# A change to a kernel

A Trainium2 kernel in raw Bass. Each change is traced through the code before it is run; then its result is given, and at the end why.

## The inputs

From the reference program:

~~~python
D_MODEL = 1024
BATCH = 1
SEQ = 256
DEPTH = 2
EPS = 1e-6
D_FF = -(-8 * D_MODEL // (3 * 256)) * 256
POOL_WINDOWS = (2, 4, 8, 16)
POOL_WIDTH = D_MODEL // 2
POOL_GROUP = POOL_WIDTH // len(POOL_WINDOWS)
HGRN_HEADS = 4
HGRN_DK = 128
HGRN_DV = (D_MODEL // 2) // HGRN_HEADS
HGRN_CHUNK = 64
HGRN_KW = HGRN_HEADS * HGRN_DK
HGRN_VW = HGRN_HEADS * HGRN_DV
HYB_IN = POOL_WIDTH + 2 * HGRN_KW + 2 * HGRN_VW
HYB_OUT = POOL_WIDTH + HGRN_VW
DIL_GROUPS = ((128, 1), (512, 4), (2048, 16))
ATT_HEADS_PER_GROUP = 8
ATT_HEAD_DIM = 64
ATT_GROUP_WIDTH = ATT_HEADS_PER_GROUP * ATT_HEAD_DIM
N_ATT_HEADS = len(DIL_GROUPS) * ATT_HEADS_PER_GROUP
ATT_QKV = 3 * len(DIL_GROUPS) * ATT_GROUP_WIDTH
ATT_OUT = ATT_GROUP_WIDTH
REL_BUCKETS = 32
REL_MAX_DIST = 2048
N_HYB = (DEPTH + 1) // 2
N_ATT = DEPTH // 2
HEAD_DIM = 128
BLOCK = 128
GRID_W = 64
NEG_INF = -1e30
RET_HEADS = D_MODEL // 256
RET_DK = 128
RET_DV = 256
RET_CHUNK = 128
RET_THETA = 10000.0
SWA_KV_HEADS = 2
def setup_inputs(seed=0):
    out = dict(first_inputs(seed))
    for name, value in second_inputs(seed + 1).items():
        if name != "x":
            out[name + "_2"] = value
    return out
def setup_inputs(seed=0):
    import zlib
    import numpy as np
    out = dict(_drawn_inputs(seed))
    spreads = {}
    factors = {'ret_norm_2': 4.264,
     'swa_q_norm_2': 8.0,
     'swa_k_norm_2': 8.0,
     'swa_sink_2': 8.0,
     'ax_q_norm_2': 8.0,
     'ax_k_norm_2': 8.0}
    for name, (base, spread) in spreads.items():
        noise = np.random.default_rng([zlib.crc32(name.encode()), seed]).standard_normal(out[name].shape)
        drawn = base * np.exp(spread * noise) if base else spread * noise
        out[name] = __import__('jax').numpy.asarray(drawn.astype(out[name].dtype))
    for name, factor in factors.items():
        out[name] = (out[name] * factor).astype(out[name].dtype)
    return out
~~~

## The kernel

This version passes the check below. Parts that the changes do not touch are left out, as marked.

~~~python
from contextlib import ExitStack
import concourse.bass as bass
from concourse import mybir
F32 = mybir.dt.float32
F32R = mybir.dt.float32r
ALU = mybir.AluOpType
ACT = mybir.ActivationFunctionType
AX = mybir.AxisListType.X
P = 128
S = 256
D = 1024
KD = D // P
# ... lines 13 to 18 left out
RAW = 6
HALF = 1024
# ... lines 21 to 24 left out
DIL_SCALE = DE ** -0.5
# ... lines 26 to 29 left out
FIRST, _n = {}, 0
ADA_FIRST = 8
EARLY = 3
for _name, _k in PHASES:
    FIRST[_name] = _n
# ... lines 35 to 62 left out
def program(nc, t):
    with ExitStack() as ctx:
        s = {name: ctx.enter_context(nc.semaphore(name)) for name in SEMS}
        raw_in = [s[f"raw_in{i}"] for i in range(RAW)]
# ... lines 67 to 70 left out
        ps = ctx.enter_context(nc.psum_tensor("ps", [P, 8, 512], F32))
        raw = sb(ctx, "raw", [P, RAW, 2 * HALF])
# ... lines 73 to 76 left out
        hhi = sb(ctx, "hhi", [P, KD, S], F32R)
        hlo = sb(ctx, "hlo", [P, KD, S], F32R)
        cols = sb(ctx, "cols", [P, NCOLS])
        ident = sb(ctx, "ident", [P, P])
        ones = sb(ctx, "ones", [P, P])
        scol = sb(ctx, "scol", [P, 8, KD])
        shcol = sb(ctx, "shcol", [P, 8, KD])
        sc = sb(ctx, "sc", [P, KD])
        stat = sb(ctx, "stat", [P, 16])
        small = sb(ctx, "small", [P, 6, 16])
        with ExitStack() as first:
            ada_ring = sb(first, "ada_ring", [P, 2, 4, 512])
            acc_a = sb(first, "acc_a", [P, 6 * 512])
            gg = sb(first, "gg", [P, 2, D])
            grow = sb(first, "grow", [P, D])
            with ExitStack() as r:
                xn1 = sb(r, "xn1", [P, 2, D])
# ... lines 94 to 104 left out
            with ExitStack() as r:
                f1 = sb(r, "f1", [P, 12, S])
                tok1 = sb(r, "tok1", [P, 2, 1024])
# ... lines 108 to 153 left out
        def flat(bank, n=2):
            return ps[:, bank:bank + n, :].rearrange("p a b -> p (a b)")
        def col(name, i=0, n=1):
            return cols[:, COLS[name] + i:COLS[name] + i + n]
        def bcast(ap, n):
            return ap.unsqueeze(1).to_broadcast([ap.shape[0], n, ap.shape[1]])
        def row_of(ap, n):
            return bass.AP(ap.tensor, ap.offset, [[0, P], [1, n]])
        SWA_CHUNKS = [24 * S] + [16 * S + 512 * i for i in range(4)]
# ... lines 163 to 168 stand in the diff
        def free_for(b):
            return b - 1 if b > 14 else b - 2
        SWA_SSQ_BANK = (0, 0, 1, 2, 2)
        def y_ready(eng, p, i):
            if i < 3:
                eng.wait_ge(s["y_bank"], 3 * p + i + 1)
            else:
                eng.wait_ge(s["pe_used"], Y_DONE[p])
# ... lines 177 to 179 left out
        def turned_ps(j, k):
            banks = TURN_BANKS[j]
            second = banks[k] in banks[:k]
            return ps[:, banks[k], second * S:(second + 1) * S]
        def bank_last(j, k):
            return max(i for i in range(KD) if TURN_BANKS[j][i] == TURN_BANKS[j][k])
        def h32_slot(j, k):
            return xn_of(j)[1][:, (k // 2) % 2, (k % 2) * S:(k % 2 + 1) * S]
# ... lines 188 to 192 left out
        def next_halves(j):
            H0 = Y_DONE[j - 1]
            return H0 + 2, H0 + 3
# ... lines 196 to 205 stand in the diff
        def dl_tile1(hd):
            return flat(3 + 3 * hd)[:, 0:768]
        def dl_tile0(hd):
# ... lines 209 to 232 left out
        def src_cols(w, col0, kh):
            return w[kh * 512:(kh + 1) * 512, bass.ds(col0, 512)].rearrange("(k p) n -> p k n", p=P), 4
# ... lines 235 to 240 left out
        HYB = [("A", 0, 0), ("B", 1024, 4), ("B", 512, 0), ("A", 1536, 512), ("B", 2048, 8)]
        QKV_B = [("B", 0, 0), ("B", 512, 4), ("B", 1024, 8)]
        QKV_A = [("A", 3072, 0), ("A", 3584, 512), ("A", 4096, 1024)]
        EVEN = [("M", 4096, (24, 1024)), ("B", 3072, 16), ("B", 3584, 20), ("A", 1024, 0), ("A", 1536, 512),
                ("B", 0, 0), ("B", 512, 4), ("B", 2048, 8), ("B", 2560, 12)]
        ODD = [("M", 1024, (8, 0)), ("B", 0, 0), ("B", 512, 4)]
# ... lines 247 to 261 stand in the diff
                for b, (_, col0, _) in enumerate(blocks):
                    for kh in range(2):
                        load(n + 2 * b + kh, it, src_cols(w, col0 + step * it, kh))
            def swiglu(n, layer):
                wi, wo = ffn_in[layer], ffn_out[layer]
                load(n, 0, src_up(wi, 0))
                load(n + 1, 0, src_up(wi, FF))
                with sp.Fori(0, (NG1 - 1) // 2) as i:
# ... lines 270 to 274 left out
            def mlp(n, layer, iters):
                wi, wo = up2[layer], down2[layer]
                load(n, 0, src_up(wi, 0))
                with sp.Fori(0, iters) as i:
                    for j in range(3):
                        load(n + 1 + 2 * j, i, src_up(wi, (3 * i + j + 1) * GW))
                        load(n + 2 + 2 * j, i, src_down(wo, (3 * i + j) * GW))
                for g in range(3 * iters, NG2):
# ... lines 283 to 293 stand in the diff
            proj(FIRST["qkv"], t["att_w_qkv"][0], QKV_A)
            with sp.Fori(0, 2) as i:
                proj(FIRST["qkv"] + 6, t["att_w_qkv"][0], QKV_B, i, 1536)
            for c in range(2):
                load(FIRST["att_out"] + c, 0, src_down(t["att_w_out"][0], c * 2 * P))
            swiglu(FIRST["ffn1"], 1)
            proj(FIRST["even_in"], t["w_in_even_2"][0], EVEN)
# ... lines 301 to 307 left out
            for i in range(4):
                tt, c = i // 2, slice((i % 2) * 512, (i % 2 + 1) * 512)
                sp.wait_ge(s["x_ready"], 4 * 7 + i + 1)
                sp.dma_start(t["out"][0, tt * P:(tt + 1) * P, c], x[:, tt, c]).then_inc(s["out_done"], 16)
            sp.wait_ge(s["out_done"], 64)
        @block.gpsimd
        def _(pool):
            def ada_blocks(first, blocks):
                for i, (j, n) in enumerate(blocks):
                    b = first + i
                    for kh in range(2):
                        if b:
                            pool.wait_ge(s["ada_step"], 8 * (b - 1) + 4 * (kh + 1))
                        src, _ = src_cols(t["ada_w"][j // 2, j % 2], n, kh)
# ... lines 322 to 325 left out
            def gain_row(j):
                if j:
                    pool.wait_ge(s["gates_ready"], j)
                pool.dma_start(grow[:, :], row_of(t["norm_post"][j // 2, j % 2], D)).then_inc(s["grow_in"], 16)
            pool.memset(att1[:, :, :], 0.0).then_inc(s["att_zero"], 1)
            SHIFT_SCALE, GATE = [0, 512, 1024, 1536], [2048, 2560]
            pool.wait_ge(s["ada_used"], ADA_FIRST)
# ... lines 333 to 348 left out
            pool.wait_ge(s["hlo_ready"], 8 * 3)
# ... lines 350 to 356 left out
            pool.wait_ge(s["hlo_ready"], 8 * 5)
# ... lines 358 to 367 left out
            pool.wait_ge(s["hlo_ready"], 8 * 7)
# ... lines 369 to 371 left out
        def _(act):
            A = nc.scalar
            def split(H, it=0):
                if isinstance(it, int) and H >= HALVES:
                    return
                n, h = H // 2, H % 2
                if h == 0:
                    act.wait_ge(raw_in[slot(n)], in_count(n) + 16 * it)
                if H >= 4:
                    act.wait_ge(s["pe_used"], H - 3 + 12 * it)
                A.copy(whi[:, H % 4, :], raw[:, slot(n), h * HALF:(h + 1) * HALF]).then_inc(s["hi_ready"], 1)
            def evac(b, done, kind, dst, f, tok, it=0, per=0):
                act.wait_ge(s["pe_used"], done + 12 * it)
                pair = pair_of(b)
                if kind == "B":
                    out = f[:, bass.ds(dst + per * it, 4), :].rearrange("p a b -> p (a b)")
                    A.copy(out, flat(pair)).then_inc(s["proj_free"], 1)
                elif kind == "A":
                    A.copy(tok[:, :, dst:dst + 512], ps[:, pair:pair + 2, :]).then_inc(s["proj_free"], 1)
                else:
                    A.copy(f[:, dst[0]:dst[0] + 2, :].rearrange("p a b -> p (a b)"), ps[:, pair, :])
                    A.copy(tok[:, :, dst[1]:dst[1] + 256], ps[:, pair + 1, :].rearrange("p (a b) -> p a b", a=2)) \
                        .then_inc(s["proj_free"], 1)
            def proj(name, blocks, f, tok, at=0, it=0, per=0, last=None):
                for b, (kind, _, dst) in enumerate(blocks):
                    for q in range(4):
                        if b == last and q == 3:
                            evac(BLOCK0[name] + at + b, 2 * FIRST[name] + 4 * (at + b + 1), kind, dst, f, tok, it, per)
                        split(2 * (FIRST[name] + 2 * (at + b)) + 4 + q, it)
                    if b != last:
                        evac(BLOCK0[name] + at + b, 2 * FIRST[name] + 4 * (at + b + 1), kind, dst, f, tok, it, per)
# ... lines 403 to 405 left out
            def rsqrt(dst, src, scale, sem_ln, n_ln, sem_r):
                A.activation(dst, src, ACT.Ln, bias=eps[:, 0:1], scale=scale).then_inc(sem_ln, 1)
                act.wait_ge(sem_ln, n_ln)
                A.activation(dst, dst, ACT.Exp, scale=-0.5).then_inc(sem_r, 1)
# ... lines 410 to 419 left out
            def square_x(j, i):
                c = slice((i % 2) * 512, (i % 2 + 1) * 512)
                act.wait_ge(s["x_ready"], 4 * (j - 1) + i + 1) if j else act.wait_ge(s["x_in"], 16)
                A.activation(xn_of(j)[0][:, i // 2, c], x[:, i // 2, c], ACT.Square,
                             accum_out=stat[:, 4 + i:5 + i]).then_inc(s["ssq_x"], 1)
            def root(dst, half, total, sem_mean, n, sem_root):
                act.wait_ge(s[sem_mean], n)
                small_n[0] += 1
                A.activation(dst, half, ACT.Ln, bias=total, scale=1.0 / D).then_inc(s["act_step"], 1)
                act.wait_ge(s["act_step"], small_n[0])
                A.activation(dst, dst, ACT.Exp, scale=-0.5).then_inc(s[sem_root], 1)
# ... lines 431 to 434 left out
            def root_x(j, tt):
                act.wait_ge(s["ssq_x"], 4 * j + 2 * tt + 2)
                root(small[:, 5, 3 + tt:4 + tt], stat[:, 5 + 2 * tt:6 + 2 * tt], small[:, 5, 7 + tt:8 + tt],
                     "mean_x", 2 * j + tt + 1, "root_x")
            def norms(j):
                if j in (1, 2, 3, 4):
                    square_y(j - 1, 0)
                    square_y(j - 1, 1)
                    root_y(j - 1, 0)
                    square_y(j - 1, 2)
                    square_x(j, 0)
                    square_y(j - 1, 3)
                    root_y(j - 1, 1)
                else:
                    square_x(j, 0)
                square_x(j, 1)
                root_x(j, 0)
# ... lines 452 to 476 stand in the diff
                H0, G = 2 * n, NG1 * call
                def body(g, it=0, before=range(2), after=range(2, 6)):
                    early = isinstance(it, int) and g < 2
# ... lines 480 to 486 left out
                    A.copy(hidhi1[:, g % 2, :], hid1[:, g % 2, :]).then_inc(s["hhid_hi"], 1)
# ... lines 488 to 526 left out
            act.dma_start(vtab[:, :], t["vtab"]).then_inc(s["const_in"], 16)
            act.dma_start(voh[:, :], t["voh"]).then_inc(s["const_in"], 16)
            act.wait_ge(s["cols_in"], 16)
# ... lines 530 to 535 stand in the diff
                             scale=1.0 / DIL_SCALE).then_inc(s["vec_dil_c"], 1)
            act.wait_ge(s["vec_dil"], 4)
            A.copy(vrow[:, 3 * VLEN_DIL:], ps[0:8, 7, :]).then_inc(s["vec_dil_c"], 1)
            act.wait_ge(s["vec_dil_c"], 4)
# ... lines 540 to 562 stand in the diff
                                 scale=-1.0).then_inc(s["sig_ready"], 1)
                    act.wait_ge(s["sig_ready"], 1)
                    A.activation(fl[:, 1024:2048], fl[:, 1024:2048], ACT.Sigmoid).then_inc(s["sig_ready"], 1)
                    tables(SILU)
                    act.wait_ge(s["pool_d"], 1)
                    A.copy(pooled[:, :, :].rearrange("p a b -> p (a b)"), flat(6)).then_inc(s["pool_dc"], 1)
                    act.wait_ge(s["lb_done"], 1)
                    act.wait_ge(s["sig_ready"], 2)
                    for h in range(HL):
                        a = h * S
                        A.activation(bandqk[:, 1024 + a:1024 + a + S], sq1[:, h, :], ACT.Copy,
                                     scale=small[:, 4, 4 + h:5 + h])
                        ins = A.activation(fl[:, 1024 + a:1024 + a + S], fl[:, 1024 + a:1024 + a + S], ACT.Identity,
                                           bias=small[:, 4, h:h + 1], scale=small[:, 4, 4 + h:5 + h])
                    ins.then_inc(s["hg_prep"], 1)
            act.wait_ge(s["proj_free"], 3)
            A.activation(fl[:, 0:1024], fl[:, 0:1024], ACT.Silu).then_inc(s["sig_ready"], 1)
            act.wait_ge(s["pool_y"], 1)
            for g in range(4):
                A.activation(y1[:, g, :], ps[:, 6 + g // 2, (g % 2) * S:(g % 2 + 1) * S], ACT.Copy,
                             scale=col("pool_scale", g)).then_inc(s["pool_yc"], 1)
            def level_copies(lv):
# ... lines 585 to 591 left out
                A.copy(kn[:, :, 1, :], k4[:, :, 1, :]).then_inc(s["hg_copied"], 1)
# ... lines 593 to 616 left out
            A.copy(att1o[:, :, :].rearrange("p a b -> p (a b)"), ps[:, 2, :]).then_inc(s["hg_merged"], 1)
            act.wait_ge(s["proj_free"], 5)
# ... lines 619 to 642 left out
            def dl_exp(p, hd, tt):
                a, n, k = (0, 768, 4 * p + 2 * hd) if tt else (768, 384, 4 * p + 2 * hd + 1)
                act.wait_ge(s["dl_z"], k + 1)
                A.activation(prob2[:, p % 2, hd, a:a + n], prob2[:, p % 2, hd, a:a + n], ACT.Exp, scale=-1.0,
                             bias=small[:, 0, k:k + 1], accum_out=small[:, 1, k:k + 1]).then_inc(s["dl_e"], 1)
            def dl_copy(p, i):
                j0, j1 = dl_unit(i)
                act.wait_ge(s["dl_t"], 5 * p + i + 1)
                A.copy(pt2[:, j0 * P:j1 * P], dl_turned(p, i)).then_inc(s["dl_tc"], 1)
# ... lines 652 to 695 left out
            def sw_exp(h):
# ... lines 697 to 701 left out
                A.activation(small[:, 3, 2 * h:2 * h + 2], small[:, 0, 2 * h:2 * h + 2], ACT.Exp,
                             bias=sinkt[:, h:h + 1]).then_inc(s["sw_sink"], 1)
# ... lines 704 to 865 left out
            def ax_exp(h):
# ... lines 867 to 869 left out
                for u in range(2):
                    A.activation(prob3[:, h % 3, u * S:(u + 1) * S], ps[:, h % 2, u * S:(u + 1) * S], ACT.Exp,
                                 bias=small[:, 0, 2 * h + u:2 * h + u + 1],
                                 accum_out=small[:, 1, 2 * h + u:2 * h + u + 1]).then_inc(s["ax_e"], 1)
            def ax_copy(h):
# ... lines 875 to 877 left out
                A.copy(pt4[:, h % 2, :], ps[:, 2, :]).then_inc(s["ax_tc"], 1)
            def ax_yhi(i):
                act.wait_ge(s["ax_o"], 2 * i + 2)
                A.copy(y3[i], ps[:, 3, :]).then_inc(s["ax_hi"], 1)
# ... lines 882 to 940 left out
        def _(dve):
            V = nc.vector
            steps = [0]
            def link(ins):
                steps[0] += 1
                ins.then_inc(s["dve_step"], 1)
                dve.wait_ge(s["dve_step"], steps[0])
            def split(H, it=0):
                if isinstance(it, int) and H >= HALVES:
                    return
                n, h = H // 2, H % 2
                dve.wait_ge(s["hi_ready"], H + 1 + 12 * it)
                V.tensor_tensor(wlo[:, H % 4, :], raw[:, slot(n), h * HALF:(h + 1) * HALF],
                                whi[:, H % 4, :].bitcast(F32), ALU.subtract).then_inc(s["lo_ready"], 1)
            def ada_item(acc, b, n, k, it=0):
                kh, kk = k // 4, k % 4
# ... lines 957 to 959 left out
                if k == 0:
                    ins = V.tensor_scalar(out, ada_ring[:, kh, kk, :], sc[:, k:k + 1], None, ALU.mult)
                else:
                    dve.wait_ge(s["ada_step"], 8 * b + k + 16 * it)
                    ins = V.scalar_tensor_tensor(out=out, in0=ada_ring[:, kh, kk, :], scalar=sc[:, k:k + 1],
                                                 in1=out, op0=ALU.mult, op1=ALU.add)
                ins.then_inc(s["ada_step"], 1)
            def ada_part(acc, b, n, kh, it=0):
# ... lines 968 to 977 stand in the diff
                    else:
                        ins = V.scalar_tensor_tensor(out=out, in0=w, scalar=sc[:, k:k + 1], in1=out, op0=ALU.mult,
                                                     op1=ALU.add)
                    if kk != mine[-1]:
                        link(ins)
                ins.then_inc(s["ada_used"], 1)
                dve.wait_ge(s["ada_used"], a + 1)
# ... lines 985 to 987 left out
            def mod_cols(j, bank):
                dve.wait_ge(s["cols_sum"], 4 + j)
                V.tensor_tensor(shcol[:, j, :], ps[:, bank, 0:8], col("b_shift", 8 * j, 8), ALU.add)
                link(V.tensor_tensor(scol[:, j, :], ps[:, bank, 8:16], col("b_scale", 8 * j, 8), ALU.add))
# ... lines 992 to 998 stand in the diff
                V.tensor_tensor(gg[:, j % 2, :], flat(bank), gg[:, j % 2, :], ALU.add).then_inc(s["gate_added"], 1)
            def gate_gain(j):
                dve.wait_ge(s["gate_added"], j + 1)
                dve.wait_ge(s["grow_in"], 16 * (j + 1))
                V.tensor_tensor(gg[:, j % 2, :], gg[:, j % 2, :], grow[:, :], ALU.mult).then_inc(s["gates_ready"], 1)
# ... lines 1004 to 1009 left out
            def mean_y(p, tt):
                dve.wait_ge(s["ssq_y"], 4 * p + 2 * tt + 1)
                V.tensor_scalar(small[:, 5, 5 + tt:6 + tt], stat[:, 2 * tt:2 * tt + 1], 1.0 / D, EPS, ALU.mult,
                                ALU.add).then_inc(s["mean_y"], 1)
            def mean_x(j, tt):
                dve.wait_ge(s["ssq_x"], 4 * j + 2 * tt + 1)
                V.tensor_scalar(small[:, 5, 7 + tt:8 + tt], stat[:, 4 + 2 * tt:5 + 2 * tt], 1.0 / D, EPS, ALU.mult,
                                ALU.add).then_inc(s["mean_x"], 1)
# ... lines 1018 to 1023 left out
            def update_x(p, tt):
                dve.wait_ge(s["root_y"], 2 * p + tt + 1)
                dve.wait_ge(s["y_gated"], 4 * p + 2 * tt + 2)
                for i in (2 * tt, 2 * tt + 1):
                    V.scalar_tensor_tensor(out=x[:, tt, cols_of(i)], in0=xn_of(p)[1][:, i % 2, :],
                                           scalar=r_y[:, tt:tt + 1], in1=x[:, tt, cols_of(i)], op0=ALU.mult,
                                           op1=ALU.add).then_inc(s["x_ready"], 1)
# ... lines 1031 to 1034 left out
            def scaled_x(j, tt, lo, hi):
                dve.wait_ge(s["root_x"], 2 * j + tt + 1)
                V.tensor_scalar(xn_of(j)[0][:, tt, lo:hi], x[:, tt, lo:hi], r_x[:, tt:tt + 1], None, ALU.mult) \
                    .then_inc(s["xn_ready"], 1)
            def renew(j, bank=None):
# ... lines 1040 to 1053 left out
                elif j:
                    add_y(p, 0)
                    add_y(p, 1)
                    mean_x(j, 0)
                    add_y(p, 2)
                    add_y(p, 3)
                scaled_x(j, 0, 0, D)
# ... lines 1061 to 1087 stand in the diff
                for b in range(len(blocks)):
                    for q in range(4):
                        split(2 * (FIRST[name] + 2 * (at + b)) + 4 + q, it)
# ... lines 1091 to 1093 left out
            def swiglu(n, call, modulations=False):
                H0, G = 2 * n, NG1 * call
                def body(g, it=0, before=range(2), after=range(2, 6), ada=None):
# ... lines 1097 to 1101 left out
                    V.tensor_tensor(hidlo1[:, g % 2, :], hid1[:, g % 2, :], hidhi1[:, g % 2, :].bitcast(F32),
                                    ALU.subtract).then_inc(s["hhid_lo"], 1)
# ... lines 1104 to 1127 left out
            def mlp(n, call, iters):
                H0, G = 2 * n, NG2 * call
                def body(g, it=0, splits=range(4)):
                    dve.wait_ge(s["mhid_hi"], G + g + 1 + 3 * it)
                    V.tensor_tensor(hidlo2[:, g % 3, :], hid2[:, g % 3, :], hidhi2[:, g % 3, :].bitcast(F32),
                                    ALU.subtract).then_inc(s["mhid_lo"], 1)
# ... lines 1134 to 1142 left out
            V.memset(ones[:, :], 1.0)
            V.memset(shcol[:, :, :], 0.0)
            V.memset(small[:, 5, :], EPS).then_inc(s["one_ready"], 1)
            dve.wait_ge(s["cols_in"], 16)
            dve.wait_ge(s["one_ready"], 1)
            V.tensor_copy(scol[:, 4:8, :].rearrange("p a b -> p (a b)"), col("g_two", 0, 32))
            link(V.tensor_scalar(col("ax_q"), col("ax_q"), HEAD_SCALE, None, ALU.mult))
# ... lines 1150 to 1164 stand in the diff
            link(V.tensor_tensor(lbt[:, 4:8], stat[:, 12:16], lbt[:, 0:4], ALU.mult))
            link(V.tensor_tensor(lbt[:, 0:4], lbt[:, 4:8], lbt[:, 4:8], ALU.subtract))
            link(V.tensor_scalar(lbt[:, 0:4], lbt[:, 0:4], 0.0, None, ALU.max))
# ... lines 1168 to 1176 stand in the diff
                if q == 1:
                    ada_part(acc_a, 2, 512 * 2, 0)
            dve.wait_ge(s["hg_prep"], 1)
            dve.wait_ge(s["sig_ready"], 3)
            V.tensor_tensor(QG, fl[:, 0:1024], fl[:, 1024:2048], ALU.mult).then_inc(s["hg_prep"], 1)
# ... lines 1182 to 1191 left out
            def level(lv):
# ... lines 1193 to 1204 left out
                V.tensor_tensor(tot[1][:, 0:nb], t3[:, :, 0], t3[:, :, 1], ALU.mult).then_inc(s["hg_step"], 1)
# ... lines 1206 to 1222 left out
            for c in range(2):
# ... lines 1224 to 1228 left out
                V.tensor_tensor(yv, yv, fl[:, 2048 + 512 * c:2560 + 512 * c], ALU.mult).then_inc(s["hg_fin"], 1)
            for c in range(2):
                dve.wait_ge(s["hyb_hi"], c + 2)
                V.tensor_tensor(hlo[:, 4 + 2 * c:6 + 2 * c, :], y1[:, 4 + 2 * c:6 + 2 * c, :],
                                hhi[:, 4 + 2 * c:6 + 2 * c, :].bitcast(F32), ALU.subtract).then_inc(s["hyb_lo"], 1)
# ... lines 1234 to 1253 left out
            def dl_scores(p, hd):
# ... lines 1255 to 1259 left out
                for tt, a, n in ((1, 0, 768), (0, 768, 384)):
# ... lines 1261 to 1265 left out
                    V.tensor_tensor_reduce(out=out.rearrange("p (g s) -> p g s", g=DG), in0=src, in1=win,
                                           scale=-DIL_SCALE, scalar=3.0e38, op0=ALU.add, op1=ALU.min,
# ... lines 1268 to 1594 left out
        def _(pe):
            def mm(out, lhsT, rhs, first=True, last=True):
                return pe.matmul(out, lhsT, rhs, start=first, stop=last, skip_group_check=True)
# ... lines 1598 to 1611 left out
            def proj(name, blocks, at=0, it=0, j=None):
                for i, (kind, _, _) in enumerate(blocks):
                    b = BLOCK0[name] + at + i
                    pair = pair_of(b)
                    H0 = 2 * (FIRST[name] + 2 * (at + i))
                    if b >= 3:
                        pe.wait_ge(s["proj_free"], free_for(b) + 3 * it)
                    for h in range(4):
                        proj_half(kind, pair, H0 + h, h, it, j if i == 0 else None)
            def proj_half(kind, pair, H, h, it=0, j=None, parts=(0, 1)):
                wh, wl = half(H, it, 2)
                for kk in parts:
                    k = 2 * h + kk
                    if j is not None:
                        turned_in(8 * j + k + 1)
                    first, last = k == 0, k == KD - 1
                    if kind in "BM":
                        for ft in range(4 if kind == "B" else 2):
                            c = slice(ft * P, (ft + 1) * P)
                            m = three(ps[:, pair + ft // 2, (ft % 2) * S:(ft % 2 + 1) * S],
                                      wh[:, kk, c], wl[:, kk, c], hhi[:, k, :], hlo[:, k, :],
                                      first and ft % 2 == 0, last and ft % 2 == 1)
                    if kind in "AM":
                        for tt in range(2):
                            ts = slice(tt * P, (tt + 1) * P)
                            c = slice(0, 512) if kind == "A" else slice(256, 512)
                            out = ps[:, pair + tt, :] if kind == "A" else \
                                ps[:, pair + 1, tt * S:(tt + 1) * S]
                            m = three(out, hhi[:, k, ts], hlo[:, k, ts], wh[:, kk, c], wl[:, kk, c],
                                      first and (kind == "A" or tt == 0), last and (kind == "A" or tt == 1))
                if parts[-1] == 1:
                    m.then_inc(s["pe_used"], 1)
# ... lines 1644 to 1679 left out
            def out_proj(name, n, yhi, ylo, at=0, first=True, last=True):
                for c in range(n):
                    H0, hi, lo = 2 * (FIRST[name] + at + c), yhi[:, 2 * c:2 * c + 2, :], ylo[:, 2 * c:2 * c + 2, :]
# ... lines 1683 to 1686 left out
            def sum_cols(acc, n, bank, tiles=range(16), warm=None):
# ... lines 1688 to 1691 left out
                m.then_inc(s["cols_sum"], 1)
# ... lines 1693 to 1696 left out
            def turn(j, warm=0):
                xn, _ = xn_of(j)
                keep_warm(warm, {1: 1, 2: 0, 3: 1, 4: 0}.get(j, 3))
                for tt in range(2):
                    for k in range(KD):
                        if k == 0 or tt == 1 and k == 2:
                            pe.wait_ge(s["xn_ready"], 3 * j + 1 + tt + k // 2)
                        m = pe.transpose(turned_ps(j, k)[:, tt * P:(tt + 1) * P],
                                         xn[:, tt, k * P:(k + 1) * P], ident[:, :])
                        if tt == 1:
                            m.then_inc(s["turned"], 1)
# ... lines 1708 to 1731 left out
            def mlp(n, call, j, iters):
                H0, G = 2 * n, NG2 * call
                def body(g, it=0):
# ... lines 1735 to 1740 left out
                    hi, lo = hid_c(hidhi2, g % 3), hid_c(hidlo2, g % 3)
# ... lines 1742 to 1750 left out
                        body(g, i)
                for g in range(3 * iters, NG2):
                    body(g)
# ... lines 1754 to 1772 stand in the diff
            pe.wait_ge(s["sil_c"], 1)
            ada_cols(0)
            warm_ones(8)
            pe.wait_ge(s["const_in"], 48)
            for g in range(DG):
# ... lines 1778 to 1796 stand in the diff
                for i in range(2):
                    m = mm(ps[:, 6 + g // 2, (g % 2) * S:(g % 2 + 1) * S], tok1[:, i, g * P:(g + 1) * P],
                           bandqk[:, (i * 4 + g) * S:(i * 4 + g + 1) * S], i == 0, i == 1)
            m.then_inc(s["pool_d"], 1)
            proj("hyb_in", HYB[2:3], 2)
            qs = f1[:, 0:4, :].rearrange("p a b -> p (a b)")
            def level_scores(lv):
# ... lines 1804 to 1811 left out
                if lv == NM - 1:
                    pe.wait_ge(s["proj_free"], 4)
# ... lines 1814 to 1818 left out
                for c in range(2 * HL):
                    cs = slice(c * P, (c + 1) * P)
                    m = mm(ps[:, bank + c // 4, (c % 4) * P:(c % 4 + 1) * P], KR[:, cs], (QG if lv else qs)[:, cs])
                m.then_inc(s["hg_scores"], 1)
# ... lines 1823 to 1830 stand in the diff
                        m = mm(ps[:, 6 + g // 2, (g % 2) * S:(g % 2 + 1) * S], poolw[:, g, :], pooled[:, g, :])
                    m.then_inc(s["pool_y"], 1)
                level_scores(i)
            QG, KR = hgrn_factors(NM)
            pe.wait_ge(s["proj_free"], 5)
# ... lines 1836 to 1873 left out
            pe.wait_ge(s["proj_free"], 13)
# ... lines 1875 to 2034 left out
            def even_out(e):
                hi, lo = (yhi3, ylo3) if e < 8 else (hhi, hlo)
# ... lines 2037 to 2244 left out
def constants():
# ... lines 2246 to 2284 left out
    def rotation(half):
        r = np.zeros((P, P), f)
        for j in range(P):
            low = j % (2 * half) < half
# ... lines 2289 to 2335 left out
~~~

## The check

Each version is built for the chip and then run in the instruction-level simulator with its race detector on. The run must end, and the outputs must be finite and agree with the reference within bounds. A version can fail by a data race, a semaphore race, a deadlock, NaN or inf, wrong values, a read of memory that it has not written, or a refusal by the build. The simulator fills memory that was never written with NaN and refuses most reads of bytes that still belong to an earlier tile.

## Change 1, to the kernel above

~~~diff
--- before.py
+++ after.py
@@ -163,6 +163,8 @@
         AX_CHUNKS = [8 * S] + [512 * i for i in range(4)]
         AX_SSQ_BANK, AX_ROT_BANK = (0, 0, 1, 6, 7), (1, 2, 3, 0, 1)
         def pair_of(b):
+            if b in (1, 2):
+                return (4, 2)[b - 1]
             if b < 14:
                 return 2 * (b % 3)
             return 4 + 2 * ((b - (14 if b < 23 else 23)) % 2)
@@ -196,10 +198,17 @@
         SPLITS = {NG2 - 2: range(2), NG2 - 1: range(-2, 0)}
         def xn_of(j):
             return (xn1, h321) if j < 4 else (xn2, h322)
+        ADA_POS, HYB_POS = (0, 1, 2, 3, 6, 7, 8, 9), (4, 5, 10, 11)
+        def pos(n):
+            return HYB_POS[n] if n < 4 else n + ADA_FIRST
         def slot(n):
-            return (n + ADA_FIRST) % RAW
+            return pos(n) % RAW
         def in_count(n):
-            return 16 * ((n + ADA_FIRST) // RAW + 1)
+            return 16 * (pos(n) // RAW + 1)
+        def ada_raw(a):
+            return raw[:, ADA_POS[a] % RAW, :]
+        def ada_raw_in(eng, a):
+            eng.wait_ge(raw_in[ADA_POS[a] % RAW], 16 * (ADA_POS[a] // RAW + 1))
         ada_flat = ada_ring[:, :, :, :].rearrange("p a b c -> p (a b c)")
         pt2, yd = ada_flat[:, 0:20 * P], ada_flat[:, 20 * P:20 * P + S]
         DL_BIAS = [s["dl_bias0"], s["dl_bias1"]]
@@ -247,15 +256,25 @@
         block = ctx.enter_context(nc.Block())
         @block.sync
         def _(sp):
+            def vacated(p):
+                if p in ADA_POS:
+                    sp.wait_ge(s["ada_used"], ADA_POS.index(p) + 1)
+                    sp.wait_ge(s["ada_pe"], ADA_POS.index(p) + 1)
+                elif p >= 0:
+                    sp.wait_ge(s["lo_ready"], 2 * HYB_POS.index(p) + 2)
+            def load_ada(a):
+                vacated(ADA_POS[a] - RAW)
+                ap, k = src_cols(t["ada_w"][0, 0], (a // 2 % 2) * 1024 + (a // 4) * 512, a % 2)
+                sp.dma_start(ada_raw(a).rearrange("p (k n) -> p k n", k=k), ap) \
+                    .then_inc(raw_in[ADA_POS[a] % RAW], 16)
             def load(n, it, src):
                 ap, k = src
-                if isinstance(it, int) and EARLY <= n < FIRST["ffn0"]:
+                if isinstance(it, int) and 4 <= n < FIRST["ffn0"]:
                     sp.wait_ge(s["lo_ready"], 2 * (n - EARLY) + 2)
-                if n >= RAW:
+                if n >= 10:
                     sp.wait_ge(s["lo_ready"], 2 * (n - RAW) + 2 + 12 * it)
-                elif n + ADA_FIRST >= RAW:
-                    sp.wait_ge(s["ada_used"], n + ADA_FIRST - RAW + 1)
-                    sp.wait_ge(s["ada_pe"], n + ADA_FIRST - RAW + 1)
+                else:
+                    vacated(pos(n) - RAW)
                 dst = raw[:, slot(n), :].rearrange("p (k n) -> p k n", k=k)
                 sp.dma_start(dst, ap).then_inc(raw_in[slot(n)], 16)
             def proj(n, w, blocks, it=0, step=0):
@@ -283,11 +302,16 @@
                     if g + 1 < NG2:
                         load(n + 1 + 2 * g, 0, src_up(wi, (g + 1) * GW))
                     load(n + min(2 + 2 * g, 2 * NG2 - 1), 0, src_down(wo, g * GW))
-            for a in range(ADA_FIRST):
-                load(a - ADA_FIRST, 0, src_cols(t["ada_w"][0, 0], (a // 2) * 512, a % 2))
-                if a == 3:
-                    sp.dma_start(x[:, :, :], t["x"][0].rearrange("(t p) n -> p t n", p=P)).then_inc(s["x_in"], 16)
-            proj(FIRST["hyb_in"], t["hyb_w_in"][0], HYB)
+            sp.dma_start(x[:, :, :], t["x"][0].rearrange("(t p) n -> p t n", p=P)).then_inc(s["x_in"], 16)
+            for a in range(4):
+                load_ada(a)
+            for b in range(2):
+                load(b, 0, src_cols(t["hyb_w_in"][0], HYB[b][1], 0))
+            for a in range(4, ADA_FIRST):
+                load_ada(a)
+            for b in range(2):
+                load(2 + b, 0, src_cols(t["hyb_w_in"][0], HYB[b][1], 1))
+            proj(FIRST["hyb_in"] + 4, t["hyb_w_in"][0], HYB[2:])
             for c in range(4):
                 load(FIRST["hyb_out"] + c, 0, src_down(t["hyb_w_out"][0], c * 2 * P))
             swiglu(FIRST["ffn0"], 0)
@@ -452,25 +476,27 @@
                 square_x(j, 2)
                 square_x(j, 3)
                 root_x(j, 1)
+            def chunk(j, k):
+                if j < 4 and k % 2:
+                    act.wait_ge(s["h32_ready"], 4 * j + k // 2 + 1)
+                    A.copy(hhi[:, k, :], h32_slot(j, k)).then_inc(s["hhi_ready"], 1)
+                elif j < 4:
+                    act.wait_ge(s["turned"], 8 * j + bank_last(j, k) + 1)
+                    if k >= 4:
+                        act.wait_ge(s["hlo_ready"], 8 * j + k - 3)
+                    A.activation(h32_slot(j, k), turned_ps(j, k), ACT.Identity, bias=shcol[:, j, k:k + 1],
+                                 scale=scol[:, j, k:k + 1])
+                    A.activation(hhi[:, k, :], turned_ps(j, k), ACT.Identity, bias=shcol[:, j, k:k + 1],
+                                 scale=scol[:, j, k:k + 1]).then_inc(s["hhi_ready"], 1)
+                else:
+                    act.wait_ge(s["turned"], 8 * j + bank_last(j, k) + 1)
+                    A.activation(hhi[:, k, :], turned_ps(j, k), ACT.Copy,
+                                 scale=scol[:, j, k:k + 1]).then_inc(s["hhi_ready"], 1)
             def pre(j):
                 if j < 4:
-                    act.wait_ge(s["mod_ready"], j + 1)
+                    act.wait_ge(s["mod_ready"], j + 2)
                 for k in range(KD):
-                    if j < 4 and k % 2:
-                        act.wait_ge(s["h32_ready"], 4 * j + k // 2 + 1)
-                        A.copy(hhi[:, k, :], h32_slot(j, k)).then_inc(s["hhi_ready"], 1)
-                    elif j < 4:
-                        act.wait_ge(s["turned"], 8 * j + bank_last(j, k) + 1)
-                        if k >= 4:
-                            act.wait_ge(s["hlo_ready"], 8 * j + k - 3)
-                        A.activation(h32_slot(j, k), turned_ps(j, k), ACT.Identity, bias=shcol[:, j, k:k + 1],
-                                     scale=scol[:, j, k:k + 1])
-                        A.activation(hhi[:, k, :], turned_ps(j, k), ACT.Identity, bias=shcol[:, j, k:k + 1],
-                                     scale=scol[:, j, k:k + 1]).then_inc(s["hhi_ready"], 1)
-                    else:
-                        act.wait_ge(s["turned"], 8 * j + bank_last(j, k) + 1)
-                        A.activation(hhi[:, k, :], turned_ps(j, k), ACT.Copy,
-                                     scale=scol[:, j, k:k + 1]).then_inc(s["hhi_ready"], 1)
+                    chunk(j, k)
                     for H in splits_after(j, k):
                         split(H)
             def swiglu(n, call):
@@ -530,6 +556,12 @@
             A.activation(sc[:, :], col("c", 0, 8), ACT.Silu).then_inc(s["sil_c"], 1)
             tables(LN_EXP)
             act.wait_ge(s["one_ready"], 1)
+            norms(0)
+            for tt, lo, hi in ((0, 0, D), (1, 0, 256), (1, 256, D)):
+                act.wait_ge(s["root_x"], tt + 1)
+                act.wait_ge(s["ssq_x"], 2 * tt + 2)
+                A.activation(xn1[:, tt, lo:hi], x[:, tt, lo:hi], ACT.Copy,
+                             scale=small[:, 5, 3 + tt:4 + tt]).then_inc(s["xn_ready"], 1)
             for g in range(3):
                 act.wait_ge(s["vec_dil"], g + 1)
                 A.activation(vrow[:, g * VLEN_DIL:(g + 1) * VLEN_DIL], ps[0:8, 4 + g, 0:VLEN_DIL], ACT.Copy,
@@ -540,23 +572,36 @@
             act.dma_start(t["vec_dil"].rearrange("g h n -> h g n"),
                           vrow[:, 0:3 * VLEN_DIL].rearrange("h (g n) -> h g n", g=3)).then_inc(s["vec_out"], 16)
             act.dma_start(t["vec_swa"], vrow[:, 3 * VLEN_DIL:]).then_inc(s["vec_out"], 16)
-            norms(0)
-            for tt, lo, hi in ((0, 0, D), (1, 0, 256), (1, 256, D)):
-                act.wait_ge(s["root_x"], tt + 1)
-                act.wait_ge(s["ssq_x"], 2 * tt + 2)
-                A.activation(xn1[:, tt, lo:hi], x[:, tt, lo:hi], ACT.Copy,
-                             scale=small[:, 5, 3 + tt:4 + tt]).then_inc(s["xn_ready"], 1)
             split(0)
-            pre(0)
+            act.wait_ge(s["mod_ready"], 1)
+            chunk(0, 0)
+            chunk(0, 1)
+            split(1)
+            chunk(0, 2)
+            chunk(0, 3)
+            split(2)
+            split(3)
             act.wait_ge(s["lb_step"], 1)
             A.activation(stat[:, 12:16], stat[:, 8:12], ACT.Exp).then_inc(s["lb_act"], 1)
             act.wait_ge(s["vec_out"], 32)
             act.dma_start(masks[:, :, :], t["masks"]).then_inc(s["band_in"], 16)
             act.dma_start(bandqk[:, :], t["band"]).then_inc(s["band_in"], 16)
             act.dma_start(poolw[:, :, :], t["pool_w"][0].rearrange("g c d -> c g d")).then_inc(s["band_in"], 16)
+            split(4)
+            split(5)
+            act.wait_ge(s["mod_ready"], 2)
+            for i in range(4, KD):
+                chunk(0, i)
+            for H in range(6, 10):
+                split(H)
+            evac(0, 6, *HYB[0][::2], f1, tok1)
+            split(10)
+            split(11)
+            evac(1, 8, *HYB[1][::2], f1, tok1)
             fl = f1[:, :, :].rearrange("p a b -> p (a b)")
-            for b in range(3):
-                proj("hyb_in", HYB[b:b + 1], f1, tok1, b)
+            for b in range(1, 3):
+                if b == 2:
+                    proj("hyb_in", HYB[b:b + 1], f1, tok1, b)
                 if b == 1:
                     act.wait_ge(s["proj_free"], 2)
                     A.activation(sq1[:, :, :].rearrange("p a b -> p (a b)"), fl[:, 1024:2048], ACT.Sigmoid,
@@ -968,10 +1013,10 @@
                 for kk in range(4):
                     ada_item(acc, b, n, 4 * kh + kk, it)
             def ada_first(a):
-                dve.wait_ge(raw_in[a % RAW], 16 * (a // RAW + 1))
+                ada_raw_in(dve, a)
                 mine = [kk for kk in range(4) if kk not in ada_direct(a)]
                 for kk in mine:
-                    k, w = 4 * (a % 2) + kk, raw[:, a % RAW, kk * 512:(kk + 1) * 512]
+                    k, w = 4 * (a % 2) + kk, ada_raw(a)[:, kk * 512:(kk + 1) * 512]
                     out = acc_a[:, (a // 2) * 512:(a // 2 + 1) * 512]
                     if k == 0:
                         ins = V.tensor_scalar(out, w, sc[:, k:k + 1], None, ALU.mult)
@@ -992,7 +1037,16 @@
                 V.scalar_tensor_tensor(out=scol[:, j, :], in0=scol[:, j, :], scalar=1.0,
                                        in1=col("g_pre", 8 * j, 8), op0=ALU.add, op1=ALU.mult) \
                     .then_inc(s["mod_ready"], 1)
-                dve.wait_ge(s["mod_ready"], j + 1)
+                dve.wait_ge(s["mod_ready"], j + 2)
+            def mod_first(part):
+                c = slice(4 * part, 4 * part + 4)
+                dve.wait_ge(s["cols_sum"], 2 * part + 2)
+                V.tensor_tensor(shcol[:, 0, c], ps[:, 2 + part, 0:4], col("b_shift", 4 * part, 4), ALU.add)
+                link(V.tensor_tensor(scol[:, 0, c], ps[:, 2 + part, 4:8], col("b_scale", 4 * part, 4), ALU.add))
+                V.scalar_tensor_tensor(out=scol[:, 0, c], in0=scol[:, 0, c], scalar=1.0,
+                                       in1=col("g_pre", 4 * part, 4), op0=ALU.add, op1=ALU.mult) \
+                    .then_inc(s["mod_ready"], 1)
+                dve.wait_ge(s["mod_ready"], part + 1)
             def gate_add(j, bank):
                 dve.wait_ge(s["gates_sum"], j + 1)
                 dve.wait_ge(s[f"wrow_in{j % 2}"], 16 * (j // 2 + 1))
@@ -1061,27 +1115,28 @@
                 mean_x(j, 1)
                 scaled_x(j, 1, 0, 256)
                 scaled_x(j, 1, 256, D)
+            def shifted(j, k):
+                dve.wait_ge(s["turned"], 8 * j + bank_last(j, k) + 1)
+                if k >= 4:
+                    dve.wait_ge(s["hlo_ready"], 8 * j + k - 3)
+                V.tensor_scalar(h32_slot(j, k), turned_ps(j, k), scol[:, j, k:k + 1], shcol[:, j, k:k + 1],
+                                ALU.mult, ALU.add).then_inc(s["h32_ready"], 1)
+            def low(j, k):
+                lo, hi = hlo[:, k, :], hhi[:, k, :].bitcast(F32)
+                if j < 4:
+                    dve.wait_ge(s["hhi_ready"], 8 * j + k + 1)
+                    V.tensor_tensor(lo, h32_slot(j, k), hi, ALU.subtract).then_inc(s["hlo_ready"], 1)
+                else:
+                    dve.wait_ge(s["hhi_ready"], 8 * j + bank_last(j, k) + 1)
+                    V.scalar_tensor_tensor(out=lo, in0=turned_ps(j, k), scalar=scol[:, j, k:k + 1], in1=hi,
+                                           op0=ALU.mult, op1=ALU.subtract).then_inc(s["hlo_ready"], 1)
             def pre(j):
-                def shifted(k):
-                    dve.wait_ge(s["turned"], 8 * j + bank_last(j, k) + 1)
-                    if k >= 4:
-                        dve.wait_ge(s["hlo_ready"], 8 * j + k - 3)
-                    V.tensor_scalar(h32_slot(j, k), turned_ps(j, k), scol[:, j, k:k + 1], shcol[:, j, k:k + 1],
-                                    ALU.mult, ALU.add).then_inc(s["h32_ready"], 1)
                 if j < 4:
-                    shifted(1)
+                    shifted(j, 1)
                 for k in range(KD):
-                    lo = hlo[:, k, :]
-                    hi = hhi[:, k, :].bitcast(F32)
-                    if j < 4:
-                        dve.wait_ge(s["hhi_ready"], 8 * j + k + 1)
-                        V.tensor_tensor(lo, h32_slot(j, k), hi, ALU.subtract).then_inc(s["hlo_ready"], 1)
-                        if k % 2 == 0 and k + 3 < KD:
-                            shifted(k + 3)
-                    else:
-                        dve.wait_ge(s["hhi_ready"], 8 * j + bank_last(j, k) + 1)
-                        V.scalar_tensor_tensor(out=lo, in0=turned_ps(j, k), scalar=scol[:, j, k:k + 1], in1=hi,
-                                               op0=ALU.mult, op1=ALU.subtract).then_inc(s["hlo_ready"], 1)
+                    low(j, k)
+                    if j < 4 and k % 2 == 0 and k + 3 < KD:
+                        shifted(j, k + 3)
                     for H in splits_after(j, k):
                         split(H)
             def proj(name, blocks, at=0, it=0):
@@ -1150,15 +1205,36 @@
             link(V.tensor_scalar(col("swa_q"), col("swa_q"), HEAD_SCALE, None, ALU.mult))
             V.tensor_tensor(stat[:, 8:12], col("lb", 0, 4), col("lb", 0, 4), ALU.subtract).then_inc(s["lb_step"], 1)
             dve.wait_ge(s["sil_c"], 1)
+            mean_x(0, 0)
+            mean_x(0, 1)
             for a in range(4):
                 ada_first(a)
-            mean_x(0, 0)
-            mean_x(0, 1)
-            for a in range(4, ADA_FIRST):
-                ada_first(a)
-            mod_cols(0, 0)
+            mod_first(0)
+            shifted(0, 1)
             split(0)
-            pre(0)
+            low(0, 0)
+            low(0, 1)
+            shifted(0, 3)
+            split(1)
+            low(0, 2)
+            low(0, 3)
+            ada_first(4)
+            split(2)
+            ada_first(5)
+            split(3)
+            ada_first(6)
+            ada_first(7)
+            split(4)
+            mod_first(1)
+            shifted(0, 5)
+            low(0, 4)
+            low(0, 5)
+            shifted(0, 7)
+            split(5)
+            low(0, 6)
+            low(0, 7)
+            split(6)
+            split(7)
             lbt = small[:, 4, :]
             dve.wait_ge(s["lb_act"], 1)
             link(V.reciprocal(lbt[:, 0:4], stat[:, 12:16]))
@@ -1168,9 +1244,11 @@
             V.tensor_scalar(lbt[:, 4:8], lbt[:, 0:4], -1.0, 1.0, ALU.mult, ALU.add).then_inc(s["lb_done"], 1)
             QG = bandqk[:, 0:1024]
             fl = f1[:, :, :].rearrange("p a b -> p (a b)")
-            proj("hyb_in", HYB[0:1], 0)
+            split(8)
+            split(9)
             ada_block(acc_a, 0, 0)
-            proj("hyb_in", HYB[1:2], 1)
+            split(10)
+            split(11)
             ada_block(acc_a, 1, 512)
             for q in range(4):
                 split(2 * (FIRST["hyb_in"] + 4) + 4 + q)
@@ -1754,19 +1832,23 @@
             def add_cols(nb):
                 pe.wait_ge(s["ada_used"], 2 * nb + 2)
                 for i in range(4 * nb, 4 * nb + 4):
-                    m = mm(ps[:, 0, i:i + 1], acc_a[:, i * P:(i + 1) * P], ones[:, 0:1], False, True)
+                    c = i % 8
+                    m = mm(ps[:, 2 + nb // 2, c:c + 1], acc_a[:, i * P:(i + 1) * P], ones[:, 0:1], False, True)
                 m.then_inc(s["cols_sum"], 1)
             def warm_ones(n):
                 for _ in range(n):
                     mm(ps[:, 1, 0:P], ones[:, :], ones[:, :])
+            def warm_cols(n):
+                for _ in range(n):
+                    mm(ps[:, 2, 2 * P:3 * P], ones[:, :], ones[:, :])
             def ada_cols(a):
-                pe.wait_ge(raw_in[a % RAW], 16 * (a // RAW + 1))
+                ada_raw_in(pe, a)
                 for kk in ada_direct(a):
                     k = 4 * (a % 2) + kk
                     for i in range(4):
-                        c = 4 * (a // 2) + i
-                        m = mm(ps[:, 0, c:c + 1], raw[:, a % RAW, kk * 512 + i * P:kk * 512 + (i + 1) * P],
-                               sc[:, k:k + 1], a == 0 and i == 0, False)
+                        c = 4 * (a // 2 % 2) + i
+                        m = mm(ps[:, 2 + a // 4, c:c + 1], ada_raw(a)[:, kk * 512 + i * P:kk * 512 + (i + 1) * P],
+                               sc[:, k:k + 1], a % 4 == 0 and i == 0, False)
                 m.then_inc(s["ada_pe"], 1)
             pe.wait_ge(s["one_ready"], 1)
             warm_ones(24)
@@ -1778,19 +1860,33 @@
                 mm(ps[0:8, 4 + g, 0:VLEN_DIL], vtab[:, 8 * g:8 * g + 8], voh[:, g * VLEN_DIL:(g + 1) * VLEN_DIL]) \
                     .then_inc(s["vec_dil"], 1)
             mm(ps[0:8, 7, :], vtab[:, 24:32], voh[:, 3 * VLEN_DIL:]).then_inc(s["vec_dil"], 1)
-            for a in range(1, ADA_FIRST):
-                ada_cols(a)
-                warm_ones(2)
-                if a in (3, 5):
-                    add_cols(a // 2 - 1)
-                if a == 5:
-                    pe.wait_ge(s["vec_dil_c"], 4)
-                    turn(0)
-                if a == 6:
-                    add_cols(2)
+            warm_ones(4)
+            ada_cols(1)
+            warm_ones(4)
+            add_cols(0)
+            ada_cols(2)
+            pe.wait_ge(s["vec_dil_c"], 4)
+            turn(0)
+            ada_cols(3)
+            warm_ones(6)
+            add_cols(1)
+            warm_ones(12)
+            for h in range(2):
+                proj_half(HYB[0][0], pair_of(0), h, h, 0, 0)
+            ada_cols(4)
+            proj_half(HYB[1][0], pair_of(1), 2, 0)
+            ada_cols(5)
+            add_cols(2)
+            proj_half(HYB[1][0], pair_of(1), 3, 1)
+            ada_cols(6)
+            ada_cols(7)
+            warm_cols(4)
             add_cols(3)
-            warm_ones(12)
-            proj("hyb_in", HYB[0:2], j=0)
+            warm_cols(8)
+            for h in range(2, 4):
+                proj_half(HYB[0][0], pair_of(0), h + 2, h, 0, 0)
+            for h in range(2, 4):
+                proj_half(HYB[1][0], pair_of(1), h + 4, h)
             pe.wait_ge(s["proj_free"], 1)
             pe.wait_ge(s["band_in"], 48)
             for g in range(4):
@@ -1823,8 +1919,8 @@
             for i in range(8):
                 b = 3 + i // 4
                 if i % 4 == 0:
-                    pe.wait_ge(s["proj_free"], b - 2)
-                proj_half(HYB[b][0], 2 * (b % 3), 2 * FIRST["hyb_in"] + 12 + i, i % 4)
+                    pe.wait_ge(s["proj_free"], (1, 3)[b - 3])
+                proj_half(HYB[b][0], pair_of(b), 2 * FIRST["hyb_in"] + 12 + i, i % 4)
                 if i == 0:
                     pe.wait_ge(s["pool_dc"], 1)
                     for g in range(4):
~~~

### Trace

1. Hunks in order.
- `pair_of`: block 1 moves to PSUM banks 4-5 and block 2 to banks 2-3.
- `pos`, `slot`, `in_count`, `ada_raw`, `ada_raw_in`: new raw ring order.
- SP: `vacated`, `load_ada`, rewritten `load`, x first, then ada 0-3, n 0-1, ada 4-7, n 2-3, n 4 on.
- ACT: `chunk` factored out of `pre`. `mod_ready` waits become j+2. `norms(0)` and the xn1 writes move ahead of the vec copies. The first 12 splits, the chunks and two evacuations are written by hand.
- DVE: `ada_first` through `ada_raw`, new `mod_first`, `shifted`/`low` factored out, and a new opening order.
- PE: columns go to banks 2 and 3, `warm_cols` is added, `proj_half` calls are interleaved with `ada_cols`, and block 4 waits for `proj_free` 3.

2. Raw ring. `ADA_POS` = 0,1,2,3,6,7,8,9 and `HYB_POS` = 4,5,10,11. Ada 4 has pos 6, slot 0, count 32; `vacated(0)` waits `ada_used` 1 and `ada_pe` 1. Ada 7 has pos 9, slot 3 and waits 4 and 4. n=0 has pos 4 and `vacated(-2)`, so no wait. n=2 has pos 10, slot 4, and `vacated(4)` waits `lo_ready` 2, after both halves of n=0. n=3 waits `lo_ready` 4. n=4 has pos 12, slot 0, and `vacated(6)` waits `ada_used` 5 and `ada_pe` 5. n=7 waits for ada 7. n=8 has pos 16, and `vacated(10)` gives index 2, `lo_ready` 6. n=9 waits 8. n=10 reuses the slot of n=4 and waits 2*4+2 = 10, which is H=8 and 9. Each slot has one DMA outstanding, so every count is the full 16 per load, as the Trainium skill's DMA page requires. The ring closes.

3. Weights against H. n=0 holds block 0 rows kh=0, n=1 block 1 kh=0, n=2 block 0 kh=1, n=3 block 1 kh=1. PE uses H=0,1 for block 0 (h=0,1), H=2,3 for block 1 (h=0,1), H=4,5 through `h + 2`, and H=6,7 through `h + 4`. PE consumes H in ascending order, so the `pe_used` H-3 wait still protects whi and wlo slot H%4. Block 0 ends at `pe_used` 6 and block 1 at 8, matching `evac(0, 6, ...)` and `evac(1, 8, ...)`. `HYB[0][::2]` is ("A", 0), matching kind and dst.

4. Modulation columns. The DMA column is (a//2%2)*1024+(a//4)*512, so the pairs of a fetch 0, 1024, 512, 1536: shift low, scale low, shift high, scale high. `add_cols` 0 and 1 fill bank 2 columns 0-3 and 4-7, and 2 and 3 fill bank 3. `mod_first(part)` reads 0:4 as shift and 4:8 as scale with `4 * part` offsets. Correct. It waits for `cols_sum` 2 and then 4. It raises `mod_ready` to 2, so j=1 reaches 3 = j+2, which is what both later waits ask.

5. Does the start flag lose a partial? At a=0 and a=4 the matmul with i=0 clears the bank, and later columns overwrite where the bit is clear. This needs `ada_direct(4)` to name a single kk; with two, the second would restart column 0. Its lines are left out. For a=0 the passing code had the same expression, which needs a single kk there. a=4 stays unseen.

6. Other starts in open banks. Block 0 is open in banks 0-1 between H=1 and H=4. In between come ada columns (bank 3), block 1 (banks 4-5) and `warm_cols` (bank 2). `warm_ones` in bank 1 ends before block 0 starts. `warm_cols` clears bank 2 bits, but part 0 is finished and was read by `mod_first(0)`. That read precedes the `hlo_ready` that the first `proj_half` needs through `turned_in`, so the two do not collide. `mod_first(1)` reads bank 3 while PE is in banks 2, 0 and 1. Block 2 enters banks 2-3 after all eight low chunks, hence after both reads.

7. Does block 1 overwrite transposes in banks 4-5? `turn(0)` waits `vec_dil_c` 4, which points to banks 4-7, but `TURN_BANKS` is left out. If chunks 0-3 lie in banks 4 and 5, the reads are done at `hlo_ready` 4, which H=0,1 waited for. A layout with chunks 4 or 5 there would be clobbered before `mod_first(1)`. The printed lines do not decide it.

8. Deadlock walk, start. ACT `norms(0)` needs `mean_x`, which DVE now does straight after `sil_c`. Then come xn1 and the vec copies, whose PE producers precede `turn(0)`. PE `ada_cols(3)` and `add_cols(1)` need ada_used 4, which DVE gives unaided. DVE `mod_first(0)`, `shifted(0,1)`, split 0, low 0, low 1, `shifted(0,3)`, split 1, low 2 and low 3 match ACT split 0, chunks 0-1, split 1, chunks 2-3. `h32_ready` 1 and 2 come before ACT needs them.

9. Walk, middle. DVE ada 4-7 need `ada_pe` only up to 4, already given. Splits 2 and 3 follow ACT. PE H=2 needs `lo_ready` 3 and H=3 needs 4; `add_cols(2)` needs `ada_used` 6 and `add_cols(3)` needs 8. DVE split 4 needs ACT split 4, which needs raw n=2 (`lo_ready` 2) and `pe_used` 1. Both are met without DVE going further. ACT split 5 needs `pe_used` 2. `mod_first(1)` then sees `cols_sum` 4. Chunk 4 waits `hlo_ready` 1, chunk 6 waits 3, `shifted` 5 waits 2 and 7 waits 4. All are met.

10. Walk, end. DVE splits 6 and 7 follow ACT's (`pe_used` 3, 4). Split 8 needs 5, which PE H=4 gives with `lo_ready` 5 and chunks 0-5. `ada_block` overwrites acc_a after `cols_sum` 4. ACT splits 10 and 11 need 7 and 8, met by H=6,7. The loop over b=1,2 skips the second projection of block 1 and keeps its branch on `proj_free` 2. No cycle.

11. Block 3 reuses banks 0-1 after `proj_free` 1, and block 4 reuses banks 2-3 after 3, the evacuation of block 2. Block 5 takes pair 4, freed by block 1, with a wait of 3. The pool matmuls in banks 6-7 come after all chunks.

12. The masks, bandqk and poolw DMAs are now issued before chunks 4-7 read their transposes. Could they alias xn1 or h321? The `vec_out` 32 wait remains for vrow. f1, opened first in the second scope, overlays xn1. Where the bands lie is left out. If they overlaid h321, the earlier order would also have lacked a wait on the last `low`. An overlay of xn1 cannot be excluded from print, but f1 already takes its offset. Evacuations into f1 and tok1 follow `hlo_ready` 8.

13. Weighing. No fault is established. The riskiest new access is block 1 into banks 4-5, closed by `turned_in` for k=0..3 if the first four chunks occupy those banks. Next are `ada_direct(4)` and the early band DMAs. The counts all agree, so a pass is forecast, with a data race as the main alternative.

Verdict before the run: it passes the check (chance of passing: 80 in 100).

### Result

The version passed the check. It also gave the right result on a Trainium2 chip.

## Why change 1 passed

A near version failed with a data race:

~~~text
PsumBankConflict: PSUM bank conflict (core 0): DVE READ(ps) and the earlier PE WRITE(ps) both use PSUM bank 3, partitions 0-31, and nothing orders them: the earlier instruction is PE instruction #210 and engine DVE is only synchronized with PE instructions through #202.
Prior Instruction I-5119 :  PE Matmult out=[dt.float32@ps_set+1792:[[4096, 128], [1, 128]]] in=[dt.float32@ones_set:[[128, 128], [1, 128]], dt.float32@ones_set:[[128, 128], [1, 128]]] start_tensor_calc=False stop_tensor_calc=False tile_size=(128, 128) tile_position=(0, 0) 
[cut]
~~~

From that version to this one:

~~~diff
--- before.py
+++ after.py
@@ -1841,5 +1841,5 @@
             def warm_cols(n):
                 for _ in range(n):
-                    mm(ps[:, 3, 2 * P:3 * P], ones[:, :], ones[:, :], False, False)
+                    mm(ps[:, 2, 2 * P:3 * P], ones[:, :], ones[:, :])
             def ada_cols(a):
                 ada_raw_in(pe, a)
~~~

The weakest place is the filler matmuls around `add_cols(3)`. `warm_cols(8)` follows it on PE at once, with no wait, while DVE leaves `cols_sum` 4 and reads `ps[:, 3, 0:4]` and `ps[:, 3, 4:8]` in `mod_first(1)`.

The near version's filler wrote `ps[:, 3, 2 * P:3 * P]`. Its message names that write: offset 1792 = 3*512 + 256, bank 3, against a DVE read. DVE is synchronized through PE #202, likely the last matmul of `add_cols(3)`; #210 is eight later, the last of `warm_cols(8)`. Different columns do not help: the PSUM page makes the hazard one of bank and quadrant, and the message reports it so.

Here the line is `mm(ps[:, 2, 2 * P:3 * P], ones[:, :], ones[:, :])`. Bank 2's DVE reads are in `mod_first(0)`. They precede its `mod_ready` wait and `low(0, 0)`, and the first block 0 `proj_half` calls `turned_in(1)` (body left out, likely a wait on `hlo_ready`) before any `warm_cols`. The default start flag clears bank 2's bits, harmless because part 0's sums are finished. Bank 3 is next written by block 2, after PE has waited for chunks that DVE computes after `mod_first(1)`.

The trace in hindsight. The forecast was right. Step 6 decided it: "`mod_first(1)` reads bank 3 while PE is in banks 2, 0 and 1". Step 13 nevertheless ranked block 1 in banks 4-5 as riskiest. Step 8 is false in "PE `ada_cols(3)` and `add_cols(1)` need ada_used 4": `ada_cols(3)` waits only for its raw load; `add_cols(1)` alone waits for 4. Step 5 says too little in "the second would restart column 0": a second start clears the whole bank's bits, so all four columns would lose the first product, not column 0 alone. Steps 5, 7 and 12 rested on left-out lines (`ada_direct`, `TURN_BANKS`, band placement), and step 6 on `turned_in`. The pass settles those doubts for the simulator, and the chip gave the right result.

To carry over. When filler matmuls are placed right after the matmul whose semaphore releases a DVE or ACT read, check that they write another PSUM bank than the one being read; disjoint columns and a cleared start flag do not separate them.
